# Host packing and load of the bf16 window mask and bf16 identity as int32 words

A Trainium2 kernel in raw Bass, reviewed for correctness before it was run.

## The reference

~~~python
import math
import jax
import jax.numpy as jnp
from jax import lax
import numpy as np
D_MODEL = 1024
BATCH = 1
SEQ = 128
DEPTH = 2
DEC_BATCH = 1
DEC_SEQ = 256
PAST_LEN = 128
GRID_W = 64
N_EVEN = (DEPTH + 1) // 2
N_ODD = DEPTH // 2
H_A = 4
DK_A = 128
DV_A = D_MODEL // 2 // H_A
F_A = H_A * DK_A
CHUNK = 64
H_B = 8
KV_B = 2
G_B = H_B // KV_B
HD_B = D_MODEL // 2 // H_B
WINDOW = 128
QBLK = 128
H_C = 8
HD_C = D_MODEL // (2 * H_C)
D_FF = 4 * D_MODEL
ROPE_BASE = 10000.0
EPS = 1e-6
D_MIX = D_MODEL
EVEN_SIZES = (F_A, F_A, F_A, H_A * DV_A, H_A * DV_A, H_B * HD_B, KV_B * HD_B, KV_B * HD_B)
EVEN_COLS = 3 * F_A + 2 * H_A * DV_A + (H_B + 2 * KV_B) * HD_B
ODD_W = H_C * 2 * HD_C
ODD_COLS = 3 * ODD_W
kernel_name = "hybrid_dit_hgrn2_swa_diffattn_step"
F32 = jnp.float32
def rms_norm(x, w):
    xf = x.astype(F32)
    y = xf * lax.rsqrt(jnp.mean(xf * xf, axis=-1, keepdims=True) + EPS)
    return (y * w.astype(F32)).astype(x.dtype)
def split_cols(a, sizes):
    out, start = [], 0
    for s in sizes:
        out.append(a[..., start:start + s])
        start += s
    return out
def ada_mods(cvec, w_ada, b_ada):
    m = jax.nn.silu(cvec) @ w_ada + b_ada
    return jnp.split(m[:, None, :], 6, axis=-1)
def rope_2d(x):
    L, d = x.shape[1], x.shape[-1]
    t = jnp.arange(L)
    row = (t // GRID_W).astype(F32)
    col = (t % GRID_W).astype(F32)
    half = d // 2
    inv = ROPE_BASE ** (-jnp.arange(0, half, 2, dtype=F32) / half)
    ang = jnp.concatenate([row[:, None] * inv, col[:, None] * inv], -1)[None, :, None, :]
    cos, sin = jnp.cos(ang), jnp.sin(ang)
    xf = x.astype(F32)
    x1, x2 = xf[..., 0::2], xf[..., 1::2]
    return jnp.stack([x1 * cos - x2 * sin, x1 * sin + x2 * cos], -1).reshape(x.shape).astype(x.dtype)
def map_query_blocks(fn, q):
    b, l = q.shape[:2]
    n = l // QBLK
    qb = jnp.moveaxis(q.reshape((b, n, QBLK) + q.shape[2:]), 1, 0)
    out = lax.map(lambda xs: fn(xs[0], xs[1]), (qb, jnp.arange(n)))
    return jnp.moveaxis(out, 0, 1).reshape((b, l) + out.shape[3:])
def hgrn_scan(q, k, v, g, s0):
    b, h, l, _ = q.shape
    n = l // CHUNK
    def chunks(a):
        return jnp.moveaxis(a.reshape(b, h, n, CHUNK, a.shape[-1]), 2, 0)
    tril = jnp.tril(jnp.ones((CHUNK, CHUNK), bool))[:, :, None]
    def step(s, xs):
        qc, kc, vc, gc = xs
        cum = jnp.cumsum(gc, axis=2)
        diff = cum[:, :, :, None, :] - cum[:, :, None, :, :]
        decay = jnp.exp(jnp.where(tril, diff, -jnp.inf))
        att = jnp.einsum('bhtk,bhsk,bhtsk->bhts', qc, kc, decay)
        o = jnp.einsum('bhts,bhsv->bhtv', att, vc) + jnp.einsum('bhtk,bhkv->bhtv', qc * jnp.exp(cum), s)
        last = cum[:, :, -1:, :]
        s_new = jnp.exp(last[:, :, 0, :])[..., None] * s + jnp.einsum('bhsk,bhsv->bhkv', kc * jnp.exp(last - cum), vc)
        return s_new, o
    s_fin, o = lax.scan(step, s0, (chunks(q), chunks(k), chunks(v), chunks(g)))
    return jnp.moveaxis(o, 0, 2).reshape(b, h, l, -1), s_fin
def hgrn_bidir(q, g_f, g_b, v, s_f0, s_b0):
    o_f, s_f = hgrn_scan(q, -jnp.expm1(g_f), v, g_f, s_f0)
    rev = lambda a: jnp.flip(a, axis=2)
    o_b, s_b = hgrn_scan(rev(q), rev(-jnp.expm1(g_b)), rev(v), rev(g_b), s_b0)
    return o_f + rev(o_b), jnp.stack([s_f, s_b], axis=1)
def hgrn_readout(o, gate, norm_w):
    o = rms_norm(o.transpose(0, 2, 1, 3), norm_w) * jax.nn.silu(gate.astype(F32))
    return o.reshape(o.shape[0], o.shape[1], -1).astype(gate.dtype)
def even_inputs(h, w_in, lb, qn_w, kn_w):
    b, l = h.shape[:2]
    qa, zf, zb, ia, ga, qb, kb, vb = split_cols(h @ w_in, EVEN_SIZES)
    def rec(a, d):
        return a.reshape(b, l, H_A, d).transpose(0, 2, 1, 3).astype(F32)
    q_r = rec(jax.nn.silu(qa), DK_A) * (DK_A ** -0.5)
    lbf = lb.astype(F32).reshape(2, H_A, 1, DK_A)
    g_f = jnp.log(lbf[0] + (1.0 - lbf[0]) * jax.nn.sigmoid(rec(zf, DK_A)))
    g_b = jnp.log(lbf[1] + (1.0 - lbf[1]) * jax.nn.sigmoid(rec(zb, DK_A)))
    v_r = rec(ia, DV_A)
    gate = ga.reshape(b, l, H_A, DV_A)
    q_a = rms_norm(qb.reshape(b, l, H_B, HD_B), qn_w)
    k_a = rms_norm(kb.reshape(b, l, KV_B, HD_B), kn_w)
    v_a = vb.reshape(b, l, KV_B, HD_B)
    return (q_r, g_f, g_b, v_r, gate), (q_a, k_a, v_a)
def swa_context_attention(q, k, v, sink):
    b, l = q.shape[:2]
    qg = q.reshape(b, l, KV_B, G_B, HD_B)
    sink_l = sink.astype(F32).reshape(KV_B, G_B, 1, 1)
    def blk(qb, _i):
        s = jnp.einsum('bqngd,bknd->bngqk', qb, k).astype(F32) * HD_B ** -0.5
        s = jnp.concatenate([s, jnp.broadcast_to(sink_l, s.shape[:-1] + (1,))], -1)
        pr = jax.nn.softmax(s, axis=-1)[..., :-1].astype(v.dtype)
        return jnp.einsum('bngqk,bknd->bqngd', pr, v)
    return map_query_blocks(blk, qg).reshape(b, l, H_B * HD_B)
def swa_latent_attention(q, k, v, k_ctx, v_ctx, sink):
    b, l = q.shape[:2]
    qg = q.reshape(b, l, KV_B, G_B, HD_B)
    pad = ((0, 0), (WINDOW, WINDOW), (0, 0), (0, 0))
    k_pad, v_pad = jnp.pad(k, pad), jnp.pad(v, pad)
    span = QBLK + 2 * WINDOW
    sink_l = sink.astype(F32).reshape(KV_B, G_B, 1, 1)
    def blk(qb, i):
        start = i * QBLK
        kw = lax.dynamic_slice_in_dim(k_pad, start, span, axis=1)
        vw = lax.dynamic_slice_in_dim(v_pad, start, span, axis=1)
        tq = start + jnp.arange(QBLK)
        tk = start - WINDOW + jnp.arange(span)
        valid = (jnp.abs(tq[:, None] - tk[None, :]) <= WINDOW) & (tk >= 0)[None, :] & (tk < l)[None, :]
        s_w = jnp.einsum('bqngd,bknd->bngqk', qb, kw).astype(F32) * HD_B ** -0.5
        s_w = jnp.where(valid, s_w, -jnp.inf)
        s_c = jnp.einsum('bqngd,bknd->bngqk', qb, k_ctx).astype(F32) * HD_B ** -0.5
        s = jnp.concatenate([s_w, s_c, jnp.broadcast_to(sink_l, s_w.shape[:-1] + (1,))], -1)
        pr = jax.nn.softmax(s, axis=-1).astype(v.dtype)
        return (jnp.einsum('bngqk,bknd->bqngd', pr[..., :span], vw)
                + jnp.einsum('bngqk,bknd->bqngd', pr[..., span:-1], v_ctx))
    return map_query_blocks(blk, qg).reshape(b, l, H_B * HD_B)
def odd_inputs(h, w_in, qn_w, kn_w):
    b, l = h.shape[:2]
    q, k, v = split_cols(h @ w_in, (ODD_W, ODD_W, ODD_W))
    q = rms_norm(q.reshape(b, l, H_C, 2, HD_C), qn_w)
    k = rms_norm(k.reshape(b, l, H_C, 2, HD_C), kn_w)
    return q, k, v.reshape(b, l, H_C, 2 * HD_C)
def rope_2d_pairs(x):
    b, l = x.shape[:2]
    return rope_2d(x.reshape(b, l, H_C * 2, HD_C)).reshape(x.shape)
def diff_lambda(lam_p, lam_init):
    lp = lam_p.astype(F32)
    return jnp.exp(jnp.sum(lp[0] * lp[1])) - jnp.exp(jnp.sum(lp[2] * lp[3])) + lam_init
def diff_attention(q, k_parts, v_parts, lam):
    sizes = [kp.shape[1] for kp in k_parts]
    def blk(qb, _i):
        s = jnp.concatenate([jnp.einsum('bqhcd,bkhcd->bhcqk', qb, kp) for kp in k_parts], -1)
        pr = jax.nn.softmax(s.astype(F32) * HD_C ** -0.5, axis=-1)
        w = (pr[:, :, 0] - lam * pr[:, :, 1]).astype(v_parts[0].dtype)
        terms, start = [], 0
        for vp, n in zip(v_parts, sizes):
            terms.append(jnp.einsum('bhqk,bkhe->bqhe', w[..., start:start + n], vp))
            start += n
        return sum(terms[1:], terms[0])
    return map_query_blocks(blk, q)
def diff_out(o, subln_w, lam_init, w_out):
    o = rms_norm(o, subln_w) * (1.0 - lam_init)
    return o.reshape(o.shape[0], o.shape[1], -1) @ w_out
def lambda_init_of(li):
    return 0.8 - 0.6 * math.exp(-0.3 * li)
def lower_bounds(lb_logits):
    sm = jax.nn.softmax(lb_logits.astype(F32), axis=0)
    return jnp.cumsum(sm, axis=0) - sm[0]
def even_layer_ctx(h, p, j, lbs):
    (q_r, g_f, g_b, v_r, gate), (q_a, k_a, v_a) = even_inputs(
        h, p['w_in_even'][j], lbs[j], p['swa_qnorm_w'][j], p['swa_knorm_w'][j])
    zeros = jnp.zeros((h.shape[0], H_A, DK_A, DV_A), F32)
    o_r, s_ctx = hgrn_bidir(q_r, g_f, g_b, v_r, zeros, zeros)
    out_a = hgrn_readout(o_r, gate, p['hgrn_norm_w'][j])
    out_b = swa_context_attention(q_a, k_a, v_a, p['swa_sink'][j])
    y = jnp.concatenate([out_a, out_b.astype(out_a.dtype)], -1) @ p['w_out_even'][j]
    return y, k_a, v_a, s_ctx.astype(h.dtype)
def even_layer_lat(h, p, j, lbs, k_ctx, v_ctx, s_ctx):
    (q_r, g_f, g_b, v_r, gate), (q_a, k_a, v_a) = even_inputs(
        h, p['w_in_even'][j], lbs[j], p['swa_qnorm_w'][j], p['swa_knorm_w'][j])
    s0 = s_ctx.astype(F32)
    o_r, _ = hgrn_bidir(q_r, g_f, g_b, v_r, s0[:, 0], s0[:, 1])
    out_a = hgrn_readout(o_r, gate, p['hgrn_norm_w'][j])
    out_b = swa_latent_attention(rope_2d(q_a), rope_2d(k_a), v_a, k_ctx, v_ctx, p['swa_sink'][j])
    return jnp.concatenate([out_a, out_b.astype(out_a.dtype)], -1) @ p['w_out_even'][j]
def odd_layer_ctx(h, p, j, li):
    q, k, v = odd_inputs(h, p['w_in_odd'][j], p['diff_qnorm_w'][j], p['diff_knorm_w'][j])
    lam_init = lambda_init_of(li)
    o = diff_attention(q, [k], [v], diff_lambda(p['diff_lambda_p'][j], lam_init))
    return diff_out(o, p['diff_subln_w'][j], lam_init, p['w_out_odd'][j]), k, v
def odd_layer_lat(h, p, j, li, k_ctx, v_ctx):
    q, k, v = odd_inputs(h, p['w_in_odd'][j], p['diff_qnorm_w'][j], p['diff_knorm_w'][j])
    lam_init = lambda_init_of(li)
    o = diff_attention(rope_2d_pairs(q), [rope_2d_pairs(k), k_ctx], [v, v_ctx],
                       diff_lambda(p['diff_lambda_p'][j], lam_init))
    return diff_out(o, p['diff_subln_w'][j], lam_init, p['w_out_odd'][j])
def sq_relu_mlp(h, w1, w2):
    return jnp.square(jax.nn.relu(h @ w1)) @ w2
def context_trunk(x, c_ctx, p):
    lbs = lower_bounds(p['hgrn_lb_logits'])
    cvec = c_ctx[None, :]
    ks, vs, ss, kd, vd = [], [], [], [], []
    for li in range(DEPTH):
        sh1, sc1, g1, sh2, sc2, g2 = ada_mods(cvec, p['w_ada'][li], p['b_ada'][li])
        h = rms_norm(x, p['norm_w'][li, 0]) * (1 + sc1) + sh1
        j = li // 2
        if li % 2 == 0:
            y, k, v, s = even_layer_ctx(h, p, j, lbs)
            ks.append(k); vs.append(v); ss.append(s)
        else:
            y, k, v = odd_layer_ctx(h, p, j, li)
            kd.append(k); vd.append(v)
        x = x + g1 * y
        h = rms_norm(x, p['norm_w'][li, 1]) * (1 + sc2) + sh2
        x = x + g2 * sq_relu_mlp(h, p['w_mlp1'][li], p['w_mlp2'][li])
    return (x, jnp.stack(ks, 1), jnp.stack(vs, 1), jnp.stack(ss, 1),
            jnp.stack(kd, 1), jnp.stack(vd, 1))
def latent_trunk(x, c, cache_k_swa, cache_v_swa, state_hgrn, cache_k_diff, cache_v_diff, p):
    lbs = lower_bounds(p['hgrn_lb_logits'])
    for li in range(DEPTH):
        sh1, sc1, g1, sh2, sc2, g2 = ada_mods(c, p['w_ada'][li], p['b_ada'][li])
        h = rms_norm(x, p['norm_w'][li, 0]) * (1 + sc1) + sh1
        j = li // 2
        if li % 2 == 0:
            y = even_layer_lat(h, p, j, lbs, cache_k_swa[:, j], cache_v_swa[:, j], state_hgrn[:, j])
        else:
            y = odd_layer_lat(h, p, j, li, cache_k_diff[:, j], cache_v_diff[:, j])
        x = x + g1 * y
        h = rms_norm(x, p['norm_w'][li, 1]) * (1 + sc2) + sh2
        x = x + g2 * sq_relu_mlp(h, p['w_mlp1'][li], p['w_mlp2'][li])
    return x
def setup_inputs(seed: int = 0) -> dict:
    key = jax.random.key(seed)
    ks = jax.random.split(key, 27)
    D = D_MODEL
    def nrm(k, shape, scale=1.0):
        return scale * jax.random.normal(k, shape, F32)
    return {
        'x_prompt': nrm(ks[0], (BATCH, SEQ, D)),
        'x_sample': nrm(ks[1], (DEC_BATCH, DEC_SEQ, D)),
        'cache_k_swa': nrm(ks[2], (DEC_BATCH, N_EVEN, PAST_LEN, KV_B, HD_B)),
        'cache_v_swa': nrm(ks[3], (DEC_BATCH, N_EVEN, PAST_LEN, KV_B, HD_B)),
        'state_hgrn': nrm(ks[4], (DEC_BATCH, N_EVEN, 2, H_A, DK_A, DV_A), 0.5),
        'cache_k_diff': nrm(ks[5], (DEC_BATCH, N_ODD, PAST_LEN, H_C, 2, HD_C)),
        'cache_v_diff': nrm(ks[6], (DEC_BATCH, N_ODD, PAST_LEN, H_C, 2 * HD_C)),
        'c': nrm(ks[7], (DEC_BATCH, D)),
        'c_ctx': nrm(ks[8], (D,)),
        'norm_w': 1.0 + nrm(ks[9], (DEPTH, 2, D), 0.02),
        'w_ada': nrm(ks[10], (DEPTH, D, 6 * D), 0.5 * D ** -0.5),
        'b_ada': nrm(ks[11], (DEPTH, 6 * D), 0.01),
        'w_in_even': nrm(ks[12], (N_EVEN, D, EVEN_COLS), D ** -0.5),
        'w_out_even': nrm(ks[13], (N_EVEN, D_MIX, D), D_MIX ** -0.5),
        'hgrn_lb_logits': nrm(ks[14], (N_EVEN, 2, F_A), 0.5),
        'hgrn_norm_w': 1.0 + nrm(ks[15], (N_EVEN, DV_A), 0.02),
        'swa_qnorm_w': 1.0 + nrm(ks[16], (N_EVEN, HD_B), 0.02),
        'swa_knorm_w': 1.0 + nrm(ks[17], (N_EVEN, HD_B), 0.02),
        'swa_sink': nrm(ks[18], (N_EVEN, H_B), 0.5),
        'w_in_odd': nrm(ks[19], (N_ODD, D, ODD_COLS), D ** -0.5),
        'w_out_odd': nrm(ks[20], (N_ODD, ODD_W, D), ODD_W ** -0.5),
        'diff_qnorm_w': 1.0 + nrm(ks[21], (N_ODD, HD_C), 0.02),
        'diff_knorm_w': 1.0 + nrm(ks[22], (N_ODD, HD_C), 0.02),
        'diff_lambda_p': nrm(ks[23], (N_ODD, 4, HD_C), 0.1),
        'diff_subln_w': 1.0 + nrm(ks[24], (N_ODD, 2 * HD_C), 0.02),
        'w_mlp1': nrm(ks[25], (DEPTH, D, D_FF), D ** -0.5),
        'w_mlp2': nrm(ks[26], (DEPTH, D_FF, D), D_FF ** -0.5),
    }
def reference(x_prompt, x_sample, cache_k_swa, cache_v_swa, state_hgrn, cache_k_diff, cache_v_diff,
              c, c_ctx, norm_w, w_ada, b_ada, w_in_even, w_out_even, hgrn_lb_logits, hgrn_norm_w,
              swa_qnorm_w, swa_knorm_w, swa_sink, w_in_odd, w_out_odd, diff_qnorm_w, diff_knorm_w,
              diff_lambda_p, diff_subln_w, w_mlp1, w_mlp2):
    p = dict(norm_w=norm_w, w_ada=w_ada, b_ada=b_ada, w_in_even=w_in_even, w_out_even=w_out_even,
             hgrn_lb_logits=hgrn_lb_logits, hgrn_norm_w=hgrn_norm_w, swa_qnorm_w=swa_qnorm_w,
             swa_knorm_w=swa_knorm_w, swa_sink=swa_sink, w_in_odd=w_in_odd, w_out_odd=w_out_odd,
             diff_qnorm_w=diff_qnorm_w, diff_knorm_w=diff_knorm_w, diff_lambda_p=diff_lambda_p,
             diff_subln_w=diff_subln_w, w_mlp1=w_mlp1, w_mlp2=w_mlp2)
    y_prompt, new_k_swa, new_v_swa, new_state_hgrn, new_k_diff, new_v_diff = context_trunk(x_prompt, c_ctx, p)
    y_sample = latent_trunk(x_sample, c, cache_k_swa, cache_v_swa, state_hgrn, cache_k_diff, cache_v_diff, p)
    return (y_prompt, y_sample, new_k_swa, new_v_swa, new_state_hgrn, new_k_diff, new_v_diff)
_drawn_inputs = setup_inputs
def setup_inputs(seed=0):
    import zlib
    import numpy as np
    out = dict(_drawn_inputs(seed))
    spreads = {}
    factors = {'cache_k_swa': 5.718,
     'cache_v_swa': 4.376,
     'state_hgrn': 8.0,
     'hgrn_norm_w': 8.0,
     'swa_qnorm_w': 8.0,
     'swa_knorm_w': 2.908,
     'swa_sink': 8.0,
     'diff_qnorm_w': 8.0,
     'diff_knorm_w': 3.52,
     'diff_subln_w': 32.994,
     'cache_k_diff': 8.0,
     'cache_v_diff': 8.0}
    for name, (base, spread) in spreads.items():
        noise = np.random.default_rng([zlib.crc32(name.encode()), seed]).standard_normal(out[name].shape)
        drawn = base * np.exp(spread * noise) if base else spread * noise
        out[name] = jnp.asarray(drawn.astype(out[name].dtype))
    for name, factor in factors.items():
        out[name] = (out[name] * factor).astype(out[name].dtype)
    return out
~~~

## The kernel before

This version passed the check below.

Parts that the change does not touch are left out, as marked.

~~~python
import math
from contextlib import ExitStack
import numpy as np
import concourse.bass as bass
from concourse import mybir
F32 = mybir.dt.float32
F32R = mybir.dt.float32r
BF16 = mybir.dt.bfloat16
U8 = mybir.dt.uint8
ALU = mybir.AluOpType
ACT = mybir.ActivationFunctionType
AX = mybir.AxisListType
P = 128
D = 1024
KT = D // P
NTOK = 384
TT = NTOK // P
UC = 256
EPS = 1e-6
H_A, H_B, H_C, HD = 4, 8, 8, 64
GRID_W = 64
LAM_INIT = 0.8 - 0.6 * math.exp(-0.3 * 1)
RAW = 4
LEVELS = 7
Z_F, Z_B, Q_A, Q_SWA, KV_SWA, V_A, GATE = (0, 1), (2, 3), (4, 5), (6, 7), (8,), (9, 10), (11, 12)
EVEN_COLS = [512, 768, 1024, 1280, 0, 256, 2560, 2816, 3072, 1536, 1792, 2048, 2304]
ODD_COLS = [part * 1024 + UC * j for j in range(4) for part in range(3)]
U_EVEN, U_OUT_E, U_MLP0, U_ODD, U_OUT_O, U_MLP1 = 0, 13, 17, 49, 61, 65
N_UNITS = 97
ADA_COLS = 24
SH1, SC1, G1, SH2, SC2, G2 = range(6)
STREAM = [("a", a) for a in range(8)]
for _u in range(16):
    STREAM += [("u", _u), ("a", 8 + _u)]
STREAM += [("u", 16)]
for _i in range(24):
    STREAM += [("u", U_MLP0 + _i), ("a", 24 + _i)]
STREAM += [("u", _u) for _u in range(U_MLP0 + 24, N_UNITS)]
POS = {item: n for n, item in enumerate(STREAM)}
N_HG = 2 * (LEVELS + 1)
N_SWA = 12
EVEN_SIDE = {(6, 1): ["hg0"], (7, 1): ["hg1", "hg2"], (8, 1): ["tq", "hg3", "hg4"]}
_swa = 0
for _n in range(8):
    EVEN_SIDE[(9 + _n // 2, _n % 2)] = [f"hg{5 + _n}", f"swa{_swa}"]
    _swa += 1
EVEN_TAIL = ["hg13", f"swa{_swa}", "hg14", f"swa{_swa + 1}", "hg15", f"swa{_swa + 2}", "tile",
             f"swa{_swa + 3}", f"swa{_swa + 4}"]
EVEN_JOBS = [j for n in range(2 * 13) for j in EVEN_SIDE.get((n // 2, n % 2), [])] + EVEN_TAIL
N_DIFF = 3 * H_C
def job(name):
    kind = name.rstrip("0123456789")
    return kind, int(name[len(kind):] or 0)
def psum_uses():
    sc, tb, ob = [], ["vecs0", "vecs1"], []
    tb += [f"x{t}" for t in range(KT)]
    ob.append("norm0")
    ob += [f"ada{a}" for a in range(8)]
    tb += [f"ada{a}" for a in range(8)]
    def swa(s):
        if s >= 1:
            tb.extend([f"swaP{s - 1}.0", f"swaP{s - 1}.1"])
        if s < N_SWA:
            sc.append(f"swa{s}")
        if s >= 1:
            ob.append(f"swaO{s - 1}")
    def even_jobs(jobs):
        for name in jobs:
            kind, i = job(name)
            if kind == "hg":
                sc.append(name)
            elif kind == "tq":
                tb.extend([f"tq{j}" for j in range(4)] + ["tk"])
            elif kind == "tile":
                sc.append("att8")
                tb.extend(["kf_turned", "kb_turned"])
                ob.extend(["state_f", "state_b"])
            else:
                swa(i)
    for u in range(13):
        ob.append(f"ada{8 + u}")
        even_jobs(EVEN_SIDE.get((u, 0), []))
        even_jobs(EVEN_SIDE.get((u, 1), []))
        tb.append(f"ada{8 + u}")
    even_jobs(EVEN_TAIL)
    for h in range(H_A):
        ob.append(f"hgO{h}")
        tb.append(f"hgN{h}")
    for u in range(13, 16):
        ob.append(f"ada{8 + u}")
        tb.append(f"ada{8 + u}")
    ob.append("norm1")
    for a in range(24, 48):
        ob.append(f"ada{a}")
        tb.append(f"ada{a}")
    ob.append("norm2")
    def diff(s):
        if s >= 1:
            tb.append(f"dP{s - 1}")
        if s < N_DIFF:
            sc.append(f"d{s}")
        if s >= 1 and (s - 1) % 3 == 2:
            h = (s - 1) // 3
            ob.append(f"dO{h}")
            tb.append(f"dN{h}")
# ... lines 106 to 113 left out
    tb.extend([f"y{n}" for n in range(6)])
    return [{name: n for n, name in enumerate(uses)} for uses in (sc, tb, ob)]
def odd_slots(u, half):
    if u == 12:
        return list(range(18, N_DIFF + 1))
    j = u // 3
    return [] if j == 0 else [6 * (j - 1) + 2 * (u % 3) + half]
def odd_turns(u):
    names = [f"t{u - 1}.0", f"t{u - 1}.1"] if u >= 1 and (u - 1) % 3 < 2 else []
    return names + (["kc0", "kc1"] if u == 2 else [])
SC_USE, TB_USE, OB_USE = psum_uses()
def step_backbone_kernel(nc, t):
    ctx = ExitStack()
    with ctx:
        def sb(name, shape, dt=F32):
            return ctx.enter_context(nc.sbuf_tensor(name, shape, dt))
        def sem(name):
            return ctx.enter_context(nc.semaphore(name))
# ... lines 132 to 138 left out
        rstd = sb("rstd", [P, NTOK])
        ident = sb("ident", [P, P])
        ones = sb("ones", [P, P])
        vecs = sb("vecs", [P, P + 32])
# ... lines 143 to 147 left out
        epsc = sb("epsc", [P, 1])
        trig = sb("trig", [P, 2, 2, HD])
        wrow = sb("wrow", [P, 4, HD])
        def arena(parts):
            held = [nc.sbuf_tensor(name, shape, dt) for name, shape, dt in parts]
            got = [h.__enter__() for h in held]
            for h in reversed(held):
                h.__exit__(None, None, None)
            return got
        xin, vrow0, vrow1 = arena([("xin", [P, TT, D], F32), ("vrow0", [P, P], F32), ("vrow1", [32, P], F32)])
        (X, hq, kk, E, vtok, att, qout, kout, vout, qT, kT, PB, PT, obuf, S0, swaK, swaV, ropeE, masks,
         wmask, idbf) = arena([
            ("X", [P, 2, 12, 129], F32),
            ("hq", [P, 12, P], F32),
# ... lines 162 to 176 left out
            ("ropeE", [P, 2, 2, 2, HD], F32),
            ("masks", [P, 8, P], U8),
            ("wmask", [P, 2, P], BF16),
            ("idbf", [P, P], BF16)])
        hidH, hidL, relu, relu2 = arena([("hidH", [P, KT, NTOK], F32R), ("hidL", [P, KT, NTOK], F32R),
                                         ("relu", [P, 2, 2 * NTOK], F32), ("relu2", [P, 2, 2 * NTOK], F32)])
# ... lines 183 to 199 left out
        G = ctx.enter_context(nc.psum_tensor("G", [P, 2, 1024], F32))
        SC = ctx.enter_context(nc.psum_tensor("SC", [P, 1024], F32))
        TB = ctx.enter_context(nc.psum_tensor("TB", [P, 512], F32))
        OB = ctx.enter_context(nc.psum_tensor("OB", [P, 512], F32))
# ... lines 204 to 219 left out
        adat = small[:, 96:100].rearrange("p (i c) -> p i c", c=2)
        const_in, x_in, vec_in, even_in, odd_in, out_dma, kd_out = (
            sem(n) for n in ("const_in", "x_in", "vec_in", "even_in", "odd_in", "out_dma", "kd_out"))
        raw_in = [sem(f"raw_in{i}") for i in range(RAW)]
        w_high, w_split, gemm_done = sem("w_high"), sem("w_split"), sem("gemm_done")
# ... lines 225 to 244 left out
        def unit_cols(w, col):
            return w[:, col:col + UC].rearrange("(k p) n -> p k n", p=P)
        @block.sync
        def _(sp):
# ... lines 249 to 260 left out
            def mlp_unit(layer, i, g):
                if i < 4:
                    src = t["w_mlp1"][layer][:, bass.ds(g * D + i * UC, UC)]
                else:
                    src = t["w_mlp2"][layer][bass.ds(g * D, D), (i - 4) * UC:(i - 3) * UC]
                return src.rearrange("(k p) n -> p k n", p=P)
            for a in range(4):
                load_ada(a)
# ... lines 269 to 299 left out
        def _(pe):
# ... lines 301 to 304 left out
            def turn(out, src, n=P):
                return pe.transpose(out, src, ident[0:n, 0:n])
            def gemm_half(u, half, form, moving, ready=None, order=range(KT), g=0):
                mH, mL = moving
# ... lines 309 to 376 left out
            def op_ready(n_before):
                return lambda n: pe.wait_ge(op_set, n_before + n + 1)
            def hg(i):
                grp, lev = i % 2, i // 2
# ... lines 381 to 387 left out
            def keys_of(ti):
                return (0, P) if ti == 0 else (P, 512)
            def swa(s):
                if s >= 1:
# ... lines 392 to 401 left out
                if s < N_SWA:
# ... lines 403 to 406 left out
                    for hh in range(2):
# ... lines 408 to 411 left out
                        if ti:
                            off = 512 * hh + (P if ti == 1 else 0)
                            mm = pe.matmul(SC[:, off:off + P], idbf[:, :], wmask[:, ti - 1, :], start=False,
                                           stop=True, skip_group_check=True)
                    mm.then_inc(sc_full, 1)
# ... lines 417 to 430 left out
            def turn_qk():
# ... lines 432 to 437 left out
                take("tb", "tk")
                pe.wait_ge(even_in, 16 * 6)
                for tt in range(TT):
                    turn(TB[:, P * tt:P * tt + P], kout[:, tt, :])
                turn(TB[:, NTOK:512], swaK[:, :]).then_inc(tb_full, 1)
            Eq, Ek = E[:, 0, :], E[:, 1, :]
            def hseg(e, part, h, n):
                return e[:, 1024 * part + UC * h + P * n:1024 * part + UC * h + P * n + P]
            def tile():
                take("sc", "att8")
# ... lines 448 to 487 left out
            def v_of(tt, h):
                return vtok[:, tt, P * h:P * h + P]
            def hg_norm(h):
                take("tb", f"hgN{h}")
# ... lines 492 to 509 left out
            SWA_FIRST = [4, 5, 6, 7, 0, 1, 2, 3]
# ... lines 511 to 575 left out
                for name in odd_turns(u):
                    take("tb", name)
                    if name.startswith("kc"):
                        pe.wait_ge(odd_in, 16 * 3)
                        for h in range(4):
                            c = D // 2 * int(name[2]) + P * h
                            mm = turn(TB[:, P * h:P * h + P], dkc[:, c:c + P])
                    else:
                        n = int(name[-1])
                        pe.wait_ge(rope_set, 3 + 2 * ((u - 1) // 3) + (u - 1) % 3 + 1)
                        for tt in range(TT):
                            mm = turn(TB[:, P * tt:P * tt + P], dout[:, (u - 1) % 3, tt, P * n:P * n + P])
                    mm.then_inc(tb_full, 1)
            for u in range(12):
                for half in range(2):
                    gemm_half(U_ODD + u, half, "tok", (opH, opL), op_ready(3 * KT) if u == 0 else None)
                    for s in odd_slots(u, half):
                        diff(s)
                turns(u)
            for s in odd_slots(12, 0):
                diff(s)
            for u in range(4):
                for half in range(2):
                    gemm_half(U_OUT_O + u, half, "fm", (opH, opL), op_ready(4 * KT) if u == 0 else None)
            norm_sum(3)
            with pe.Fori(0, 4) as g:
                mlp_group(U_MLP1, g, False, 5 * KT)
            for n in range(6):
                take("tb", f"y{n}")
                for u in (N_UNITS - 2, N_UNITS - 1):
                    pe.wait_ge(g_free[u % 2], u // 2 + 1)
                for q in range(4):
                    k = 4 * (n % 2) + q
                    mm = turn(TB[:, P * q:P * q + P], xT[:, k, P * (n // 2):P * (n // 2) + P])
                mm.then_inc(tb_full, 1)
        @block.scalar
        def _(act):
            steps = [0]
            def settle(ins):
                steps[0] += 1
                ins.then_inc(act_step, 1)
                act.wait_ge(act_step, steps[0])
            def full(buf, name):
                uses, filled = {"sc": (SC_USE, sc_full), "tb": (TB_USE, tb_full), "ob": (OB_USE, ob_full)}[buf]
                act.wait_ge(filled, uses[name] + 1)
            def unit_out(u, n_cols):
                act.wait_ge(gemm_done, u + 1)
                g = G[:, u % 2, :]
                return g.rearrange("p (m n) -> p m n", m=2)[:, :, 0:NTOK] if n_cols == "fm" else g[:, 0:3 * UC]
            def split_high(u, pos, g=0, per=0):
                act.wait_ge(raw_in[pos % RAW], 16 * (pos // RAW + 1) + 16 * (per // RAW) * g)
                if u >= 2:
                    act.wait_ge(gemm_done, u - 1 + 8 * g)
                act.activation(wH[:, u % 2, :, :], raw[:, pos % RAW, :, :], ACT.Copy).then_inc(w_high, 1)
            def split(u):
                if u < N_UNITS:
                    split_high(u, POS["u", u])
            def ada_copy(n_ob, g=0):
                act.wait_ge(ob_full, n_ob + 1 + 8 * g)
                act.activation(adarow[:, :], OB[:, 0:UC], ACT.Copy).then_inc(ob_free, 1)
            def norm(n, source_ready):
                for k in range(KT):
                    source_ready(k)
                    if k >= 2:
                        act.wait_ge(sq_used, (KT - 1) * n + k - 1)
                    act.activation(nbuf[:, k % 2, :], xT[:, k, :], ACT.Square).then_inc(sq_set, 1)
                full("ob", f"norm{n}")
                act.activation(rstd[:, :], OB[:, 0:NTOK], ACT.Ln, bias=epsc[:, :], scale=1.0 / D).then_inc(ob_free, 1)
                act.wait_ge(ob_free, OB_USE[f"norm{n}"] + 1)
                act.activation(rstd[:, :], rstd[:, :], ACT.Exp, scale=-0.5).then_inc(rstd_set, 1)
            def shift(n, n_op):
                part = SH1 if n % 2 == 0 else SH2
                for k in range(KT):
                    act.wait_ge(scaled_set, KT * n + k + 1)
                    for c, (a, b) in enumerate(((0, P), (P, NTOK))):
                        ins = act.activation(opH[:, k, a:b], nbuf[:, k % 2, a:b], ACT.Identity,
                                             bias=mods[:, n // 2, KT * part + k, c:c + 1])
                    ins.then_inc(oph_set, 1)
            act.dma_start(ident[:, :], t["ident"]).then_inc(const_in, 16)
            for part, src in ((vrow0[0:32, :], t["norm_w"].rearrange("l n (t q) -> (l n t) q", q=P)),
                              (vrow0[32:P, :], t["b_ada"].rearrange("l (i q) -> (l i) q", q=P)),
                              (vrow1[0:8, :], t["c_ctx"].rearrange("(i q) -> i q", q=P)),
                              (vrow1[8:16, :], t["c"].rearrange("o (i q) -> (o i) q", q=P)),
                              (vrow1[16:24, :], t["hgrn_lb_logits"].rearrange("o d (h q) -> (o d h) q", q=P)),
                              (vrow1[24:25, :], t["hgrn_norm_w"]),
                              (vrow1[25:26, :], t["diff_subln_w"]),
                              (vrow1[26:32, :], t["c_ctx"].rearrange("(i q) -> i q", q=P)[0:6, :])):
                act.dma_start(part, src).then_inc(vec_in, 16)
            act.dma_start(xin[:, 0, :], t["x_prompt"][0]).then_inc(x_in, 16)
            act.dma_start(wrow[:, 0, :], t["swa_qnorm_w"].broadcast_to([P, HD])).then_inc(even_in, 16)
            act.dma_start(wrow[:, 1, :], t["swa_knorm_w"].broadcast_to([P, HD])).then_inc(even_in, 16)
            act.dma_start(wrow[:, 2, :], t["diff_qnorm_w"].broadcast_to([P, HD])).then_inc(even_in, 16)
            act.dma_start(wrow[:, 3, :], t["diff_knorm_w"].broadcast_to([P, HD])).then_inc(even_in, 16)
            act.dma_start(sinkb, t["swa_sink"].broadcast_to([P, H_B])).then_inc(even_in, 16)
            act.dma_start(trig[:, :, :, :], t["trig"]).then_inc(even_in, 16)
            act.dma_start(masks[:, :, :].rearrange("p l k -> p (l k)").bitcast(mybir.dt.int32), t["masks"]).then_inc(even_in, 16)
            act.dma_start(wmask[:, :, :], t["wmask"]).then_inc(even_in, 16)
            act.dma_start(idbf[:, :], t["idbf"]).then_inc(even_in, 16)
            act.dma_start(swaK[:, :], t["cache_k_swa"][0, 0].rearrange("s n d -> s (n d)")).then_inc(even_in, 16)
            act.dma_start(swaV[:, :], t["cache_v_swa"][0, 0].rearrange("s n d -> s (n d)")).then_inc(even_in, 16)
            act.dma_start(S0[:, :, :, :], t["state_hgrn"][0, 0].rearrange("d h k v -> k d h v")).then_inc(even_in, 16)
            full("tb", "vecs0")
            act.activation(vecs[:, 0:P], TB[:, 0:P], ACT.Copy).then_inc(tb_free, 1)
            full("tb", "vecs1")
            act.activation(vecs[:, P:P + 32], TB[:, 0:32], ACT.Copy).then_inc(tb_free, 1)
            act.wait_ge(tb_free, 2)
            act.activation(sgt, vecs[:, P:P + 16], ACT.Exp, scale=-1.0).then_inc(cexp_set, 1)
            act.wait_ge(lbmax_sub, 1)
            act.activation(lb, lb, ACT.Exp).then_inc(cexp_set, 1)
            for k in range(KT):
                full("tb", f"x{k}")
                act.activation(xT[:, k, :], TB[:, 0:NTOK], ACT.Copy).then_inc(tb_free, 1)
            act.wait_ge(ones_set, 1)
            norm(0, lambda k: act.wait_ge(tb_free, TB_USE[f"x{k}"] + 1))
            for a in range(8):
                ada_copy(OB_USE[f"ada{a}"])
            split(0)
            split(1)
            shift(0, 0)
            def gates(u):
                d, i = u // 2, u % 2
                if u >= 2:
                    act.wait_ge(scans_done, u - 1)
                    act.wait_ge(k_set, u - 1)
                e = kk[:, d, 6 * i:6 * i + 6, :].rearrange("p a b -> p (a b)")
                act.activation(e.rearrange("p (m n) -> p m n", m=2), unit_out(u, "fm"), ACT.Exp,
                               scale=-1.0).then_inc(g_free[u % 2], 1)
                act.wait_ge(g_free[u % 2], u // 2 + 1)
                settle(act.activation(e, e, ACT.Ln, bias=ones[:, 0:1]))
                act.activation(E[:, i, 0:768], e, ACT.Exp, scale=-1.0).then_inc(sig_set, 1)
            def log_gates(u):
                act.wait_ge(f_set, u + 1)
                act.activation(E[:, u % 2, 1024:1792], E[:, u % 2, 0:768], ACT.Ln).then_inc(logf_set, 1)
            def silu_part(dst, u):
                settle(act.activation(dst.rearrange("p (m n) -> p m n", m=2), unit_out(u, "fm"), ACT.Exp, scale=-1.0))
                settle(act.activation(dst, dst, ACT.Ln, bias=ones[:, 0:1]))
                act.activation(dst, dst, ACT.Exp, scale=-1.0).then_inc(silu_sig, 1)
            def qk_rs(n_ss, count):
                act.wait_ge(ss_set, n_ss)
                settle(act.activation(rs[:, 0:count], ss[:, 0:count], ACT.Ln, bias=epsc[:, :], scale=1.0 / HD))
                act.activation(rs[:, 0:count], rs[:, 0:count], ACT.Exp, scale=-0.5).then_inc(rs_set, 1)
            def hg_exps(i):
                if i // 2 < LEVELS:
                    act.wait_ge(hg_arg, i + 1)
                    e = E[:, i % 2, :].rearrange("p (a b) -> p a b", a=2)[:, :, 0:768]
                    act.activation(e, e, ACT.Exp).then_inc(hg_exp, 1)
            def swa(s):
                if s >= 1:
                    b = s - 1
                    nk = P if b // 4 == 0 else NTOK
                    for hh in range(2):
                        full("tb", f"swaP{b}.{hh}")
                        act.activation(PT[:, NTOK * hh:NTOK * hh + nk], TB[:, 0:nk], ACT.Copy).then_inc(tb_free, 1)
                if s < N_SWA:
                    nk = P if s // 4 == 0 else NTOK
                    act.wait_ge(negm_set, s + 1)
                    for hh in range(2):
                        ins = act.activation(PB[:, NTOK * hh:NTOK * hh + nk], SC[:, 512 * hh:512 * hh + nk], ACT.Exp,
                                             bias=negm[:, hh:hh + 1], scale=HD ** -0.5, accum_out=ssum[:, hh:hh + 1])
                    ins.then_inc(sc_free, 1)
                    act.activation(esink, dsink, ACT.Exp).then_inc(exp_set, 1)
                if s >= 1:
                    b = s - 1
                    full("ob", f"swaO{b}")
                    act.activation(obuf[:, b % 4, P * (b // 4):P * (b // 4) + P], OB[:, 0:P], ACT.Copy).then_inc(ob_free, 1)
            def tile():
                act.wait_ge(tile_arg, 1)
                full("sc", "hg15")
                Xf = X[:, 0, :, :].rearrange("p (h s) n -> p h s n", h=H_A)
                Xb = X[:, 1, :, :].rearrange("p (h s) n -> p h s n", h=H_A)
                def part(e, n):
                    return E[:, e, 1024 * n:1024 * n + 1024].rearrange("p (h s n) -> p h s n", h=H_A, s=2)
                act.activation(part(0, 0), Xf[:, :, 1:3, 1:129], ACT.Exp)
                act.activation(part(0, 1), part(0, 1), ACT.Exp)
                act.activation(part(1, 0), part(1, 0), ACT.Exp)
                act.activation(part(1, 1), Xb[:, :, 0:3:2, 0:P], ACT.Exp)
                act.activation(tot[:, 0, :], Xf[:, :, 1, P], ACT.Exp)
                act.activation(tot[:, 1, :], Xb[:, :, 2, P], ACT.Exp).then_inc(tile_exp, 1)
                full("sc", "att8")
                act.activation(kk[:, 0, 0:8, :].rearrange("p a b -> p (a b)"), SC[:, :], ACT.Copy).then_inc(sc_free, 1)
                for d, name in enumerate(("kf_turned", "kb_turned")):
                    full("tb", name)
                    act.activation(kk[:, 1, 4 * d:4 * d + 4, :].rearrange("p a b -> p (a b)"), TB[:, :],
                                   ACT.Copy).then_inc(tb_free, 1)
                for d, name in enumerate(("state_f", "state_b")):
                    full("ob", name)
                    act.activation(X[:, 1, 4 * d:4 * d + 4, 0:P], OB[:, :].rearrange("p (a b) -> p a b", a=4),
                                   ACT.Copy).then_inc(ob_free, 1)
                act.wait_ge(ob_free, OB_USE["state_b"] + 1)
                act.dma_start(t["new_state_hgrn"][0, 0].rearrange("d h k v -> k (d h) v"),
                              X[:, 1, 0:8, 0:P]).then_inc(out_dma, 16)
            def even_jobs(jobs):
                for name in jobs:
# ... lines 769 to 847 left out
            def added(base):
                def wait(k):
                    u = base + k // 2
                    act.wait_ge(g_free[u % 2], u // 2 + 1)
                return wait
            norm(1, added(U_OUT_E))
            shift(1, 2 * KT)
# ... lines 855 to 953 left out
        def _(dve):
# ... lines 955 to 1063 left out
            def hg_muls(i):
                grp, lev = i % 2, i // 2
                if i >= N_HG:
                    return
                if i == 0:
                    dve.wait_ge(k_set, 4)
                if lev == LEVELS:
                    full("sc", f"hg{i - 2}")
                    dve.tensor_tensor(E[:, grp, 1024:1792], kk[:, 0, 6 * grp:6 * grp + 6, :].rearrange("p a b -> p (a b)"),
                                      kk[:, 1, 6 * grp:6 * grp + 6, :].rearrange("p a b -> p (a b)"),
                                      ALU.add).then_inc(hg_mul, 1)
                    return
                dve.wait_ge(hg_exp, i + 1)
                hf = 2 ** lev
# ... lines 1078 to 1084 left out
            def hg_pick(i):
                grp, lev = i % 2, i // 2
                full("sc", f"hg{i}")
                dve.copy_predicated(att[:, 6 * grp:6 * grp + 6, :],
                                    masks[:, lev:lev + 1, :].broadcast_to([P, 6, P]),
                                    SC[:, 0:768].rearrange("p (a b) -> p a b", a=6)).then_inc(sc_free, 1)
            def swa(s):
# ... lines 1092 to 1262 left out
        def _(pool):
# ... lines 1264 to 1270 left out
            pool.memset(cst[:, :, :], 0.0).then_inc(cst_zero, 1)
            pool.wait_ge(even_in, 16 * 12)
            def tables(dst, w0):
                for n in range(2):
                    for cs in range(2):
                        w = wrow[:, w0 + n:w0 + n + 1, :].broadcast_to([P, 2, HD])
                        ins = pool.tensor_tensor(dst[:, n, cs, :, :], trig[:, cs, :, :], w, ALU.mult)
                return ins
            settle(tables(ropeE, 0))
            pool.wait_ge(tb_full, TB_USE[f"x{KT - 1}"] + 1)
# ... lines 1281 to 1286 left out
            def hg_args(i):
                grp, lev = i % 2, i // 2
                if lev >= LEVELS:
                    return
                if i == 0:
                    pool.wait_ge(scans_done, 4)
# ... lines 1293 to 1297 left out
                def halves(d, off):
                    x = X[:, d, 6 * grp:6 * grp + 6, off:off + P]
                    return x.rearrange("p a (c h j) -> p a c h j", h=2, j=hf)
                def mid(d):
                    return halves(d, 0)[:, :, :, 1, 0:1].broadcast_to([P, 6, nb, hf])
                q = E[:, grp, 0:768].rearrange("p (a c h j) -> p a c h j", a=6, h=2, j=hf)
                k = E[:, grp, 1024:1792].rearrange("p (a c h j) -> p a c h j", a=6, h=2, j=hf)
# ... lines 1305 to 1308 left out
                                   ALU.subtract).then_inc(hg_arg, 1)
            def rope(x, tmp, tab, w, out, heads):
                c, s = (tab[:, n, :, :].rearrange("p t (o d) -> p t o d", o=1).broadcast_to([P, 2, heads, HD])
                        for n in range(2))
                pool.tensor_tensor(out[:, 0], x[:, 0], w.broadcast_to([P, heads, HD]), ALU.mult)
                pool.tensor_tensor(tmp, x[:, 1:3], s, ALU.mult)
                settle(pool.tensor_tensor(out[:, 1:3], x[:, 1:3], c, ALU.mult))
                for tt in range(2):
                    for o in range(2):
                        ins = pool.tensor_tensor(out[:, 1 + tt, :, o::2], out[:, 1 + tt, :, o::2],
                                                 tmp[:, tt, :, 1 - o::2], ALU.add)
                return ins
            def even_unit_rope(u):
                n = u - Q_SWA[0]
                pool.wait_ge(xr_set, n + 1)
                heads = 4 if u in Q_SWA else 2
                x = PB[:, 0:3 * HD * heads].rearrange("p (t h d) -> p t h d", t=TT, d=HD)
                tmp = PT[:, 0:2 * HD * heads].rearrange("p (t h d) -> p t h d", t=2, d=HD)
                if u in Q_SWA:
                    out = qout[:, :, :].rearrange("p t (h o d) -> p t h o d", o=2, d=HD)[:, :, :, n, :]
                else:
                    out = kout[:, :, :].rearrange("p t (h d) -> p t h d", d=HD)
                qk = 0 if u in Q_SWA else 1
                rope(x, tmp, ropeE[:, qk], wrow[:, qk:qk + 1, :], out, heads).then_inc(rope_set, 1)
            def tile_args():
                pool.wait_ge(sc_full, SC_USE["hg15"] + 1)
                Xf = X[:, 0, :, :].rearrange("p (h s) n -> p h s n", h=H_A)
                Xb = X[:, 1, :, :].rearrange("p (h s) n -> p h s n", h=H_A)
                qb = E[:, 0, 1024:2048].rearrange("p (h s n) -> p h s n", h=H_A, s=2)
                kf = E[:, 1, 0:1024].rearrange("p (h s n) -> p h s n", h=H_A, s=2)
                pool.tensor_tensor(qb, Xb[:, :, 1:3, P:P + 1].broadcast_to([P, H_A, 2, P]), Xb[:, :, 1:3, 0:P], ALU.subtract)
                pool.tensor_tensor(kf, Xf[:, :, 0:2, P:P + 1].broadcast_to([P, H_A, 2, P]), Xf[:, :, 0:2, 1:129],
                                   ALU.subtract).then_inc(tile_arg, 1)
            for u in range(4):
                keys(u)
            hg_args(0)
            hg_args(1)
            for u in range(6, 13):
                if u in Q_SWA + KV_SWA:
                    even_unit_rope(u)
                for half in range(2):
                    for name in EVEN_SIDE.get((u, half), []):
                        kind, i = job(name)
                        if kind == "hg":
                            hg_args(i + 2)
            for name in EVEN_TAIL:
                kind, i = job(name)
                if kind == "hg":
                    hg_args(i + 2)
                elif kind == "tile":
                    tile_args()
            pool.wait_ge(op_set, 2 * KT)
            pool.wait_ge(out_dma, 16 * 3)
            pool.dma_start(dkc[:, :], t["cache_k_diff"][0, 0].rearrange("s h c d -> s (h c d)")).then_inc(odd_in, 16)
            pool.dma_start(dvc[:, :], t["cache_v_diff"][0, 0].rearrange("s h e -> s (h e)")).then_inc(odd_in, 16)
            pool.dma_start(lamp[:, :, :], t["diff_lambda_p"].rearrange("o a d -> o (a d)").broadcast_to([P, 4 * HD])
                           .rearrange("p (a d) -> p a d", a=4)).then_inc(odd_in, 16)
            tables(ropeO, 2).then_inc(rope_tab, 1)
            def relu_squares(base, g, n_hid):
                for i in range(4):
                    u = base + i
                    pool.wait_ge(g_free[u % 2], u // 2 + 1 + 4 * g)
                    if i >= 2:
                        pool.wait_ge(hid_set, n_hid + i - 1 + 4 * g)
                    pool.tensor_tensor(relu2[:, u % 2, :], relu[:, u % 2, :], relu[:, u % 2, :],
                                       ALU.mult).then_inc(relu2_set, 1)
            with pool.Fori(0, 4) as g:
                relu_squares(U_MLP0, g, 0)
            pool.wait_ge(rope_tab, 1)
            for j in range(4):
                for part in range(2):
                    pool.wait_ge(xr_set, 3 + 2 * j + part + 1)
                    if j:
                        pool.wait_ge(tb_full, TB_USE[f"t{3 * (j - 1) + part}.1"] + 1)
                    if j and part:
                        pool.wait_ge(kd_out, 16 * j)
                    x = draw[:, :].rearrange("p (t h d) -> p t h d", t=TT, d=HD)
                    tmp = dsq[:, 0:512].rearrange("p (t h d) -> p t h d", t=2, d=HD)
                    out = dout[:, part, :, :].rearrange("p t (h d) -> p t h d", d=HD)
                    rope(x, tmp, ropeO[:, part], wrow[:, 2 + part:3 + part, :], out, 4).then_inc(rope_set, 1)
                    if part:
                        pool.wait_ge(rope_set, 3 + 2 * (j + 1))
                        pool.dma_start(t["new_k_diff"][0, 0].rearrange("s h c d -> s (h c d)")[:, UC * j:UC * j + UC],
                                       dout[:, 1, 0, :]).then_inc(kd_out, 16)
            pool.wait_ge(out_dma, 16 * 4)
            pool.wait_ge(kd_out, 16 * 4)
            with pool.Fori(0, 4) as g:
                relu_squares(U_MLP1, g, 16)
_INS = ["x_prompt", "x_sample", "cache_k_swa", "cache_v_swa", "state_hgrn", "cache_k_diff", "cache_v_diff",
        "c", "c_ctx", "norm_w", "w_ada", "b_ada", "w_in_even", "w_out_even", "hgrn_lb_logits", "hgrn_norm_w",
        "swa_qnorm_w", "swa_knorm_w", "swa_sink", "w_in_odd", "w_out_odd", "diff_qnorm_w", "diff_knorm_w",
        "diff_lambda_p", "diff_subln_w", "w_mlp1", "w_mlp2"]
_OUTS = [("y_prompt", (1, 128, 1024)), ("y_sample", (1, 256, 1024)), ("new_k_swa", (1, 1, 128, 2, 64)),
         ("new_v_swa", (1, 1, 128, 2, 64)), ("new_state_hgrn", (1, 1, 2, 4, 128, 128)),
         ("new_k_diff", (1, 1, 128, 8, 2, 64)), ("new_v_diff", (1, 1, 128, 8, 128))]
def shape_constants():
    import ml_dtypes
    at = np.arange(P)
    masks = np.zeros((P, 8, P), np.uint8)
    for lev in range(LEVELS):
        same_block = (at[:, None] >> (lev + 1)) == (at[None, :] >> (lev + 1))
        other_half = (at[:, None] >> lev) != (at[None, :] >> lev)
        masks[:, lev, :] = same_block & other_half
    masks[:, LEVELS, :] = np.eye(P)
    masks = masks.reshape(P, 8 * P).view(np.int32)
    wmask = np.zeros((P, 2, P), np.float32)
    wmask[:, 0, :][at[None, :] > at[:, None]] = -1e30
    wmask[:, 1, :][at[None, :] < at[:, None]] = -1e30
    pos = np.arange(2 * P)
    row, col = (pos // GRID_W).astype(np.float32), (pos % GRID_W).astype(np.float32)
    half = HD // 2
    inv = (np.float32(10000.0) ** (-np.arange(0, half, 2, dtype=np.float32) / half)).astype(np.float32)
    ang = np.concatenate([row[:, None] * inv, col[:, None] * inv], -1)
    cos, sin = np.cos(ang), np.sin(ang)
    trig = np.zeros((P, 2, 2, HD), np.float32)
    for tt in range(2):
        rows = slice(P * tt, P * tt + P)
        trig[:, 0, tt, 0::2], trig[:, 0, tt, 1::2] = cos[rows], cos[rows]
        trig[:, 1, tt, 0::2], trig[:, 1, tt, 1::2] = sin[rows], -sin[rows]
    return {"ident": np.eye(P, dtype=np.float32), "masks": masks, "wmask": wmask.astype(ml_dtypes.bfloat16),
            "idbf": np.eye(P, dtype=np.float32).astype(ml_dtypes.bfloat16), "trig": trig}
def kernel(**inputs):
    import concourse.bacc as _bacc
    from concourse.bass_utils import run_bass_kernel_spmd as _run
    nc = _bacc.Bacc("TRN2", target_bir_lowering=False, num_devices=1)
    arrays, t = {}, {}
    consts = shape_constants()
    for name in _INS + list(consts):
        a = np.ascontiguousarray(inputs[name] if name in inputs else consts[name])
        arrays[f"in_{name}"] = a
        t[name] = nc.dram_tensor(f"in_{name}", a.shape, mybir.dt.from_np(a.dtype), kind="ExternalInput").ap()
    for name, shape in _OUTS:
        t[name] = nc.dram_tensor(f"out_{name}", shape, F32, kind="ExternalOutput").ap()
    step_backbone_kernel(nc, t)
    r = _run(nc, [arrays], core_ids=[0])
    return tuple(r.results[0][f"out_{name}"] for name, _ in _OUTS)
~~~

## The change

The bf16 window mask and bf16 identity are now prepared on the host with plain numpy. The upper 16 bits of each float32 are kept, and pairs of them are viewed as int32 words. The kernel loads these words through int32 views of the same SBUF tensors, as it already does for the byte masks, so `ml_dtypes` is no longer needed. The matmuls still read `wmask` and `idbf` as bf16.

~~~diff
--- before.py
+++ after.py
@@ -6,8 +6,9 @@
 F32 = mybir.dt.float32
 F32R = mybir.dt.float32r
 BF16 = mybir.dt.bfloat16
 U8 = mybir.dt.uint8
+I32 = mybir.dt.int32
 ALU = mybir.AluOpType
 ACT = mybir.ActivationFunctionType
 AX = mybir.AxisListType
 P = 128
@@ -667,11 +668,11 @@
             act.dma_start(wrow[:, 2, :], t["diff_qnorm_w"].broadcast_to([P, HD])).then_inc(even_in, 16)
             act.dma_start(wrow[:, 3, :], t["diff_knorm_w"].broadcast_to([P, HD])).then_inc(even_in, 16)
             act.dma_start(sinkb, t["swa_sink"].broadcast_to([P, H_B])).then_inc(even_in, 16)
             act.dma_start(trig[:, :, :, :], t["trig"]).then_inc(even_in, 16)
-            act.dma_start(masks[:, :, :].rearrange("p l k -> p (l k)").bitcast(mybir.dt.int32), t["masks"]).then_inc(even_in, 16)
-            act.dma_start(wmask[:, :, :], t["wmask"]).then_inc(even_in, 16)
-            act.dma_start(idbf[:, :], t["idbf"]).then_inc(even_in, 16)
+            act.dma_start(masks[:, :, :].rearrange("p l k -> p (l k)").bitcast(I32), t["masks"]).then_inc(even_in, 16)
+            act.dma_start(wmask[:, :, :].rearrange("p a k -> p (a k)").bitcast(I32), t["wmask"]).then_inc(even_in, 16)
+            act.dma_start(idbf[:, :].bitcast(I32), t["idbf"]).then_inc(even_in, 16)
             act.dma_start(swaK[:, :], t["cache_k_swa"][0, 0].rearrange("s n d -> s (n d)")).then_inc(even_in, 16)
             act.dma_start(swaV[:, :], t["cache_v_swa"][0, 0].rearrange("s n d -> s (n d)")).then_inc(even_in, 16)
             act.dma_start(S0[:, :, :, :], t["state_hgrn"][0, 0].rearrange("d h k v -> k d h v")).then_inc(even_in, 16)
             full("tb", "vecs0")
@@ -1400,10 +1401,11 @@
         "diff_lambda_p", "diff_subln_w", "w_mlp1", "w_mlp2"]
 _OUTS = [("y_prompt", (1, 128, 1024)), ("y_sample", (1, 256, 1024)), ("new_k_swa", (1, 1, 128, 2, 64)),
          ("new_v_swa", (1, 1, 128, 2, 64)), ("new_state_hgrn", (1, 1, 2, 4, 128, 128)),
          ("new_k_diff", (1, 1, 128, 8, 2, 64)), ("new_v_diff", (1, 1, 128, 8, 128))]
+def bf16_words(a):
+    return (a.view(np.uint32) >> 16).astype(np.uint16).view(np.int32)
 def shape_constants():
-    import ml_dtypes
     at = np.arange(P)
     masks = np.zeros((P, 8, P), np.uint8)
     for lev in range(LEVELS):
         same_block = (at[:, None] >> (lev + 1)) == (at[None, :] >> (lev + 1))
@@ -1424,10 +1426,10 @@
     for tt in range(2):
         rows = slice(P * tt, P * tt + P)
         trig[:, 0, tt, 0::2], trig[:, 0, tt, 1::2] = cos[rows], cos[rows]
         trig[:, 1, tt, 0::2], trig[:, 1, tt, 1::2] = sin[rows], -sin[rows]
-    return {"ident": np.eye(P, dtype=np.float32), "masks": masks, "wmask": wmask.astype(ml_dtypes.bfloat16),
-            "idbf": np.eye(P, dtype=np.float32).astype(ml_dtypes.bfloat16), "trig": trig}
+    return {"ident": np.eye(P, dtype=np.float32), "masks": masks, "wmask": bf16_words(wmask.reshape(P, 2 * P)),
+            "idbf": bf16_words(np.eye(P, dtype=np.float32)), "trig": trig}
 def kernel(**inputs):
     import concourse.bacc as _bacc
     from concourse.bass_utils import run_bass_kernel_spmd as _run
     nc = _bacc.Bacc("TRN2", target_bir_lowering=False, num_devices=1)
~~~

## The check

The check is the build for the chip, then a run in the instruction-level simulator with its race detector on. The run must end, and the outputs must be finite and agree with the reference within bounds. The ways it can end:

A. it passes
B. a data race: two accesses to the same memory (SBUF, PSUM or DRAM) that nothing orders, a PSUM bank conflict among them
C. a semaphore race: a wait that different increments can meet, or an increment or clear that is not ordered with a wait and can change what the wait sees
D. deadlock or hang: instructions wait on each other for ever, whether the build finds the cycle, the simulator stops, or the run times out
E. NaN or inf turns up in an output or on the way
F. wrong values: finite, but they differ from the reference by more than the check allows
G. a read of memory that was never written or still holds another tile's data, or an access out of bounds
H. the build refuses the kernel: no space, an operand or instruction that the hardware rules do not allow, or a check of the builder such as low-precision accumulation
I. the chip stops the program with an error

## The review, before the run

The change touches two constants, two DMAs and the helper `bf16_words`. No engine instruction, wait or increment is added or moved.

**Shapes and dtypes of the transfers.**
- `wmask.reshape(P, 2 * P)` is float32 [128, 256]. After `view(np.uint32) >> 16` and `astype(np.uint16)` it is 256 halfwords per row, and `view(np.int32)` gives [128, 128].
- The destination `wmask[:, :, :].rearrange("p a k -> p (a k)").bitcast(I32)` is 256 bf16 per partition, which is 128 int32. The shapes match.
- `np.eye(P)` becomes [128, 64], and `idbf[:, :].bitcast(I32)` is 128 bf16, which is 64 int32. The shapes match.
- Both arrays are C-contiguous at each `view`. `astype` keeps the order and the last axis is even, so numpy accepts the widening view.
- Source and destination are both int32, so the DMA makes no cast. That matters because the Trainium skill's DMA page ties a casting DMA to the GpSimd queue, and these DMAs are issued from `act`.
- `mybir.dt.from_np` already handles int32 for `masks`.

**Layout.** On a little-endian host, element 2k of a row is the low half of word k, and it lands at the lower address. The flattened row order `(a k)` is the order of `reshape(P, 2 * P)`, so `wmask[:, 0, :]` and `wmask[:, 1, :]` keep their contents.

**Alignment and bounds.** An int32 view must start on a 4-byte boundary. `masks` sits just before `wmask` in the arena, takes 8 * 128 = 1024 bytes and was already loaded through an int32 view. `wmask` adds 512 bytes, so both new views stay aligned. The bytes written are 512 and 256 per partition, exactly the extents of the tensors, so nothing is left unwritten and no neighbour is touched.

**Numerics.** Dropping the low half truncates where the old conversion rounded.
- 1.0 is 0x3F800000, so the identity is exact at 0x3F80, and zeros are exact.
- -1e30 is 0xF149F2CA. Rounding gives 0xF14A and truncation gives 0xF149, about -9.95e29.
- The mask enters by `pe.matmul(SC[:, off:off + P], idbf[:, :], wmask[:, ti - 1, :], start=False, ...)`. The other terms of each product are zeros against finite values, so no NaN arises.
- The ScalarE `Exp` then sees about -1.2e29 after `scale=HD ** -0.5`, which is 0 either way.
- The diagonal blocks are unmasked, so every row keeps a real maximum.

**Semaphore counts.** `even_in` still receives 12 increments of 16: four `wrow`, `sinkb`, `trig`, `masks`, `wmask`, `idbf`, `swaK`, `swaV`, `S0`. `pool.wait_ge(even_in, 16 * 12)` still totals 192. The PE's `pe.wait_ge(even_in, 16 * 6)` in `turn_qk` does not by itself cover these loads. The pool's full wait precedes `ropeE`, the ropes and their `rope_set`, so the ordering does not rest on that wait alone. None of this chain changes.

**Buffer reuse.** The two DMAs write the same arena bytes at the same place in the `act` queue as before. Any overlap with `xin` or with the later `hidH` arena is ordered as in the version that passed.

**Names.** `I32` is defined at module level. The removed `import ml_dtypes` was local to `shape_constants`, and its only two uses there are gone. `masks` keeps its own `.view(np.int32)`.

**Least trusted place.** This is the `bitcast` from bf16 to int32, because it must rescale the partition step (128 to 64 for `idbf`) as well as the count. The u8-to-int32 `bitcast` of `masks` does the same rescaling by a factor of four and already passes. That leaves only a dtype-specific refusal as a possibility, and nothing in the code suggests one.

Chances: A 96%, B 0.5%, C 0.5%, D 0.3%, E 0.4%, F 1%, G 0.3%, H 0.9%, I 0.1%.

Forecast: A

## The result

The version passed the check.

## Which parts matter

Each of these was run through the same check:

- the change without its part at lines 671 to 673 (from `act.dma_start(masks[:, :, :].rearrange("p l k -> p (l k)").bitcast(myb`) of the kernel before: was refused by the build ("AssertionError: in_.size() = 16384, out.size() = 32768 in_.shape = (128, 128), out.shape = (128, 2, 128) /   line 1444, in kernel: step_backbone_kernel(nc, t) /   line 612, in step_backbone_kernel: @block.scalar")

## Why

Apart from the mask's large negative value, which is truncated to 0xF149 instead of rounded to 0xF14A, the same bytes reach the same SBUF addresses, and every access after that is unchanged. The change has a host half and a DMA half, and they must agree on the element count.

**Element counts.** For the mask, `bf16_words(wmask.reshape(P, 2 * P))` turns 256 floats per row into 256 halfwords, then 128 int32 words. The destination `wmask[:, :, :].rearrange("p a k -> p (a k)").bitcast(I32)` is 256 bf16 per partition, which is also 128 words. For the identity, 128 halfwords become 64 words on both sides.

The run without lines 671 to 673 decides this point. With the host half kept and the old DMAs restored, the build refused the kernel: "in_.size() = 16384, out.size() = 32768 in_.shape = (128, 128), out.shape = (128, 2, 128)". Those are the mask's shapes: 128 × 128 words against 128 × 2 × 128 bf16 elements. The builder compares element counts, not bytes. By the same arithmetic `idbf` would give 8192 against 16384, but that run shows only the mask's refusal. The opposite half, new DMAs with the old bf16 host arrays, was not run.

**Byte order and layout.** `.astype(np.uint16).view(np.int32)` puts the even column in the low half of each word. On a little-endian host that half is at the lower address, so the bf16 columns keep their order. The row order of `reshape(P, 2 * P)` is the order `(a k)`, so `wmask[:, ti - 1, :]` selects the same plane as before.

**Numerics.** `>> 16` truncates where the old conversion rounded. It is exact for 0.0 and for 1.0, which becomes 0x3F80. The value -1e30 is 0xF149F2CA and becomes 0xF149, about -9.95e29, instead of 0xF14A. The mask is added to the scores by `idbf[:, :], wmask[:, ti - 1, :], start=False`. After `scale=HD ** -0.5` the exponent is still near -1.2e29, so the softmax weight is zero in both versions.

A constant that bf16 cannot hold exactly, and whose rounding mattered, would not be safe under this helper. A missing shift would be worse. The halfword of 1.0 would be its low half, 0x0000, so the identity would be all zeros and the window mask would add nothing. Shapes and dtypes would still match, so the build would have no size mismatch to report. This was not run.

**Synchronisation.** Both DMAs stay at the same place in the `act` queue and each still adds 16 to `even_in`. The twelve increments still total 192, as `pool.wait_ge(even_in, 16 * 12)` expects. A dropped load would leave the total at 176 and that wait could never be met; this was not run.

**Bounds and alignment.** The bytes written are still 512 and 256 per partition, the full extent of each tensor. `masks`, which precedes `wmask` in the arena list, was already loaded through an int32 view, and its 1024 bytes and the mask's 512 are multiples of four.

The evidence does not measure the numeric effect of truncation: the version that rounds and the version that truncates both passed, but their outputs are not compared with each other. The waits that lead from the loads to the matmuls reading `idbf` and `wmask` are partly in lines left out. Their soundness rests on this version passing and on the change not touching the order of operations.

## On a chip

The simulator pass does not time a real chip, where the twelve loads sharing `even_in` can finish out of order. The Trainium skill's page "DMA: Bandwidth & Descriptors" says that a partial count on a shared semaphore does not show which transfer has landed. In the code the pool's wait for 16 * 12 is a full total, while `pe.wait_ge(even_in, 16 * 6)` is not; the change alters neither, and no chip run is shown.

## The review in hindsight

The forecast was right. The deciding step was counting words on both sides of each DMA: [128, 128] for the mask and [128, 64] for the identity, "The shapes match." The run with the old DMA lines restored confirms that this count is what the build enforces, and it names exactly the [128, 128] source.

The second useful step was working out truncation with bit patterns (0xF149 against 0xF14A) and following the value through the scale to `Exp`. That closed wrong values by numbers instead of by trust in the constant.

The place named as least trusted, the bf16 to int32 `bitcast`, was a sensible choice, and the build accepted it. The review shows no real flaw. Its remark that the ordering does not rest on the `16 * 6` wait alone leans on a chain that is partly in lines left out.

## What to carry to other kernels

When a constant is repacked into wider words on the host, recount the elements on both sides of the DMA: the build refused the half-applied change here over element counts. Equal counts do not prove the contents, so also check the byte order, the row order and which half of each word is kept. Where a rounding conversion becomes a truncation, work out each distinct constant in bits and follow it to its use.
